# A change to a kernel

A Trainium2 kernel in Tile for eight cores. Each change is traced through the code before it is run; then its result is given, and at the end why.

## The inputs

From the reference program:

~~~python
D_MODEL = 1024
BATCH = 1
SEQ = 512
DEPTH = 2
A_HEADS = 4
A_NOPE = 64
A_ROPE = 32
A_V = 64
Q_LORA = 192
KV_LORA = 128
ROPE_THETA = 10000.0
B_HEADS = 4
B_DIM = 64
DILATED_PATTERNS = ((128, 1), (512, 4), (2048, 16))
DIL_BLOCK = 128
C_HEADS = 4
C_DIM = 64
IDX_HEADS = 8
IDX_DIM = 32
IDX_TOPK_MAX = 256
D_HEADS = 4
D_QK = 32
D_V = 64
BRANCH_WIDTH = 256
MIX_WIDTH = 4 * BRANCH_WIDTH
NUM_BUCKETS = 32
MAX_DISTANCE = 2048
BIAS_HEADS = B_HEADS + C_HEADS + D_HEADS
Q_BLOCK = 128
NEG_INF = -1e30
EPS = 1e-6
SPLIT_SIZES = (
    Q_LORA, KV_LORA, A_ROPE, BRANCH_WIDTH,
    BRANCH_WIDTH, BRANCH_WIDTH, BRANCH_WIDTH, BRANCH_WIDTH,
    BRANCH_WIDTH, BRANCH_WIDTH, BRANCH_WIDTH, IDX_HEADS * IDX_DIM, IDX_DIM, IDX_HEADS, BRANCH_WIDTH,
    2 * D_HEADS * D_QK, 2 * D_HEADS * D_QK, D_HEADS * D_V, BRANCH_WIDTH,
)
IN_COLS = sum(SPLIT_SIZES)
kernel_name = "hybrid_mla_dilated_dsa_diff_parallel_heads"
_drawn_inputs = setup_float32
def setup_float32(seed: int = 0) -> dict:
    key = jax.random.key(0)
    ks = jax.random.split(key, 12)
    nrm = jax.random.normal
    return {
        "x": nrm(ks[0], (BATCH, SEQ, D_MODEL), jnp.float32),
        "w_in": nrm(ks[1], (DEPTH, D_MODEL, IN_COLS), jnp.float32) * D_MODEL ** -0.5,
        "w_out": nrm(ks[2], (DEPTH, MIX_WIDTH, D_MODEL), jnp.float32) * MIX_WIDTH ** -0.5,
        "norm_pre": 1.0 + 0.05 * nrm(ks[3], (DEPTH, D_MODEL), jnp.float32),
        "norm_post": 1.0 + 0.05 * nrm(ks[4], (DEPTH, D_MODEL), jnp.float32),
        "mla_q_norm": 1.0 + 0.05 * nrm(ks[5], (DEPTH, Q_LORA), jnp.float32),
        "mla_kv_norm": 1.0 + 0.05 * nrm(ks[6], (DEPTH, KV_LORA), jnp.float32),
        "mla_w_uq": nrm(ks[7], (DEPTH, Q_LORA, A_HEADS * (A_NOPE + A_ROPE)), jnp.float32) * Q_LORA ** -0.5,
        "mla_w_ukv": nrm(ks[8], (DEPTH, KV_LORA, A_HEADS * (A_NOPE + A_V)), jnp.float32) * KV_LORA ** -0.5,
        "diff_lambda": 0.1 * nrm(ks[9], (DEPTH, 4, D_QK), jnp.float32),
        "diff_subln": 1.0 + 0.05 * nrm(ks[10], (DEPTH, D_V), jnp.float32),
        "rel_bias": 0.5 * nrm(ks[11], (NUM_BUCKETS, BIAS_HEADS), jnp.float32),
    }
def setup_float32(seed=0):
    import zlib
    import numpy as np
    out = dict(_drawn_inputs(seed))
    spreads = {}
    factors = {'mla_q_norm': 3.823}
    for name, (base, spread) in spreads.items():
        noise = np.random.default_rng([zlib.crc32(name.encode()), seed]).standard_normal(out[name].shape)
        drawn = base * np.exp(spread * noise) if base else spread * noise
        out[name] = jnp.asarray(drawn.astype(out[name].dtype))
    for name, factor in factors.items():
        out[name] = (out[name] * factor).astype(out[name].dtype)
    return out
def setup_inputs():
    return {k: jnp.asarray(v).astype(jnp.bfloat16) for k, v in setup_float32(0).items()}
~~~

## The kernel

This version passes the check below. Parts that the changes do not touch are left out, as marked.

~~~python
import math
import numpy as np
import ml_dtypes
from concourse import mybir
import concourse.bass as bass
ALU = mybir.AluOpType
ACT = mybir.ActivationFunctionType
AX = mybir.AxisListType.X
F32 = mybir.dt.float32
BF16 = mybir.dt.bfloat16
NEG = -1e30
EPS = 1e-6
BUCKET_START = [0, 1, 2, 3, 4, 5, 6, 7, 8, 9, 10, 11, 12, 13, 14, 15, 16, 22, 30, 40, 54, 73, 99, 134, 182, 246, 332, 450]
FL = 1024
FC = 640
NR = 4
def input_shard_spec():
    return {
        "x": (None, ("core_b", "hbm", "core_a"), None),
        "mla_w_uq": (None, None, ("core_b", "hbm")),
        "mla_w_ukv": (None, None, ("core_b", "hbm")),
    }
def _bf(a):
    return np.ascontiguousarray(a).astype(ml_dtypes.bfloat16)
def _consts():
# ... lines 26 to 31 left out
    mult = (d <= 128).astype(np.int64) + (d % 4 == 0) + (d % 16 == 0)
# ... lines 33 to 42 left out
    eye = np.eye(128, dtype=np.float32)
# ... lines 44 to 46 left out
    dup = np.tile(np.eye(64, dtype=np.float32), (2, 2))
# ... lines 48 to 77 left out
    return _bf(np.tile(cmask.reshape(8, 1, 64, 512), (1, 2, 1, 1)).reshape(1024, 512)), _bf(e), _bf(sel), _bf(np.concatenate([eye, flip, dup], 1)), rk.reshape(512, 128), rq.reshape(128, 256), small
def kernel(tc, ins, outs):
# ... lines 80 to 82 left out
    RG = [list(range(8))]
    ccm, ce, csel, ceye, crk, crq, csm = _consts()
    ccm = nc.inline_tensor(ccm, "c_cm")
    ce, csel, ceye = nc.inline_tensor(ce, "c_e"), nc.inline_tensor(csel, "c_sel"), nc.inline_tensor(ceye, "c_eye")
# ... lines 87 to 89 left out
    with (
# ... lines 91 to 99 left out
        tc.tile_pool(name="dr", bufs=1, space=bass.MemoryType.DRAM) as dr,
        tc.manual_schedule(),
    ):
        def mm_ps():
            return pmm.tile([128, 512], F32, name="mm")
        def tp_ps():
            return ptp.tile([128, 4, 128], F32, name="tp")
        def sm_ps():
            return po.tile([128, 512], F32, name="o")
        dma = nc.sync.dma_start
        adma = nc.scalar.dma_start
        def halves(t, src):
            for c in range(2):
                dma(out=t[64 * c:64 * c + 64, :], in_=src[c])
        h_sb = cst.tile([128, 512], F32, name="h_sb")
        xb = cst.tile([128, 512], BF16, name="xb")
        small = cst.tile([128, 228], F32, name="small")
        pairf = small[:, 64:192]
        epsb = small[:, 29:30]
        eye = cst.tile([128, 384], BF16, name="eye")
        ident, flip, dup = eye[:, 0:128], eye[:, 128:256], eye[:, 256:384]
        gpre, gpost = [None, None], [None, None]
        def gain(dst, src, L, nm, q):
            a = cst.tile([128, 512], BF16, name=f"{nm}{L}")
            for c in range(2):
                q(out=a[64 * c:64 * c + 64, :], in_=src[L, 512 * c:512 * c + 512].partition_broadcast(64))
            dst[L] = a
        W1, WK4, W2, WKR, WT, WUQ, WUKV, GB, GQ, WO, WC = ([None, None] for _ in range(11))
        wv = [w_in[L, :, :].rearrange("(k p) n -> p k n", p=128) for L in range(2)]
        def load_w1(L):
            w1 = wp.tile([128, 8, 296], BF16, name="w1")
            dma(out=w1[:, :, 256:296], in_=wv[L][:, :, 2656:2696])
            for i in range(2):
                dma(out=w1[:, 4 * i:4 * i + 4, 0:256], in_=wv[L][:, 4 * i:4 * i + 4, 2400:2656])
            W1[L] = w1
        def prep_w1(L):
            wk4 = wp.tile([128, 8, 4, 32], BF16, name="wk4")
            for i in range(4):
                (nc.vector if L == 0 and i % 2 else nc.gpsimd).tensor_copy(wk4[:, :, i, :], W1[L][:, :, 256:288])
            WK4[L] = wk4
        def load_w2(L):
            w2 = wp.tile([128, 8, 352], BF16, name="w2")
            for i in range(2):
                dma(out=w2[:, 4 * i:4 * i + 4, :], in_=wv[L][:, 4 * i:4 * i + 4, 0:352])
            W2[L] = w2
        def load_gq(L, q):
            gqb = wp.tile([128, 4], BF16, name="gqb")
            for i, n in ((0, 128), (1, 64)):
                q(out=gqb[0:n, i:i + 1], in_=ins["mla_q_norm"][L, 128 * i:128 * i + n].unsqueeze(1))
            q(out=gqb[:, 2:3], in_=ins["mla_kv_norm"][L, :].unsqueeze(1))
            GB[L] = gqb
        def load_sub(L):
            for c in range(2):
                dma(out=GB[L][64 * c:64 * c + 64, 3:4], in_=ins["diff_subln"][L, :].unsqueeze(1))
        def prep_w2(L):
            w2, gqb = W2[L], GB[L]
            wkr = wp.tile([128, 8, 2, 64], BF16, name="wkr")
            gp = nc.gpsimd.tensor_copy
            for c in range(2):
                gp(wkr[:, :, 0, 32 * c:32 * c + 32], w2[:, :, 320:352])
                gp(wkr[:, :, 1, 32 * c:32 * c + 16], w2[:, :, 336:352])
                gp(wkr[:, :, 1, 32 * c + 16:32 * c + 32], w2[:, :, 320:336])
            gq = wp.tile([128, 4], F32, name="gq")
            gp(gq[:, 0:1], gqb[:, 0:1])
            gp(gq[0:64, 1:2], gqb[0:64, 1:2])
            gp(gq[:, 2:3], gqb[:, 2:3])
            GQ[L], WKR[L] = gq, wkr
        def load_wt(L, blocks):
            if WT[L] is None:
                WT[L] = wp.tile([128, 8, 640], BF16, name="wt")
            for c0, blk in blocks:
                dma(out=WT[L][:, :, blk * 64:blk * 64 + 64], in_=wv[L][:, :, bass.ds(c0 + 64 * hd, 64)])
        WT_QK = ((864, 0), (3208, 1), (608, 4), (2952, 5))
        WT_VG = ((1120, 2), (3464, 3), (352, 6), (1376, 7), (3720, 8), (3720, 9))
        def load_wu(L):
            wukv = wp.tile([128, 128], BF16, name="wukv")
            dma(out=wukv[:], in_=ins["mla_w_ukv"][L, :, :])
            wuq = wp.tile([128, 2, 128], BF16, name="wuq")
            for i, n in ((0, 128), (1, 64)):
                dma(out=wuq[0:n, i, 0:96], in_=ins["mla_w_uq"][L, 128 * i:128 * i + n, :])
            WUQ[L], WUKV[L] = wuq, wukv
        def prep_wu(L):
            wuq = WUQ[L]
            for i, n in ((0, 128), (1, 64)):
                nc.gpsimd.tensor_copy(wuq[0:n, i, 96:112], wuq[0:n, i, 80:96])
                nc.gpsimd.tensor_copy(wuq[0:n, i, 112:128], wuq[0:n, i, 64:80])
            nc.gpsimd.tensor_scalar(out=GQ[L][:, 3:4], in0=GB[L][:, 3:4], scalar1=0.2 + 0.6 * math.exp(-0.3 * L), scalar2=None, op0=ALU.mult)
        def load_wc(L, kv):
            if WC[L] is None:
                WC[L] = wq.tile([128, 8, 1024], BF16, name="wc")
            wc = WC[L]
            if kv:
                for i in range(4):
                    dma(out=wc[:, 2 * i:2 * i + 2, 256:768], in_=wv[L][:, 2 * i:2 * i + 2, 1888:2400])
            else:
                for i in range(2):
                    dma(out=wc[:, 4 * i:4 * i + 4, 0:256], in_=wv[L][:, 4 * i:4 * i + 4, 1632:1888])
                    dma(out=wc[:, 4 * i:4 * i + 4, 768:1024], in_=wv[L][:, 4 * i:4 * i + 4, 2696:2952])
        def load_wo(L):
            wo = wq.tile([128, 8, 1024], BF16, name="wo")
            hdn = lambda a: w_out[L, a:a + 256, :].rearrange("(h d) n -> d h n", d=64)
            for i in range(4):
                dma(out=wo[0:64, i:i + 1, :], in_=hdn(0)[:, i:i + 1, :])
                dma(out=wo[64:128, i:i + 1, :], in_=hdn(256)[:, i:i + 1, :])
            for i in range(2):
                dma(out=wo[:, 4 + i, :], in_=w_out[L, 768 + 128 * i:896 + 128 * i, :])
                dma(out=wo[:, 6 + i, :], in_=w_out[L, 512 + 128 * i:640 + 128 * i, :])
            WO[L] = wo
        for c in range(2):
            dma(out=xb[64 * c:64 * c + 64, :], in_=x[0, :, 512 * c:512 * c + 512])
        adma(out=small[:], in_=csm[:, :])
        adma(out=eye[:], in_=ceye[:, :])
        gain(gpre, ins["norm_pre"], 0, "gpre", adma)
        load_w1(0)
        pid = nc.partition_id()
        par = pid // 4
        hd = pid % 4
        e_sb = cst.tile([35, FL + FC], BF16, name="e_sb")
        dma(out=e_sb[:, 0:FL], in_=ce[:, bass.ds(64 - 64 * par, FL)])
        dma(out=e_sb[:, FL:FL + FC], in_=ce[:, bass.ds(512 - 128 * hd - 64 * par, FC)])
        rball = cst.tile([32, 12], BF16, name="rball")
        dma(out=rball[:], in_=ins["rel_bias"][:, :])
        rb = cst.tile([35, 36], BF16, name="rb")
        load_w2(0)
        cm = cst.tile([128, 512], BF16, name="cm")
        dma(out=cm[:], in_=ccm[bass.ds(256 * hd + 128 * par, 128), :])
        rk = cst.tile([128, 2, 64], F32, name="rk")
        dma(out=rk[64:128, :, :].rearrange("p a b -> p (a b)"), in_=crk[bass.ds(128 * hd + 64 * par, 64), :])
        rq = cst.tile([128, 256], F32, name="rq")
        lamp = cst.tile([128, 2, 128], BF16, name="lamp")
        tab = cst.tile([128, 5, 512], BF16, name="tab")
        tabr = wk.tile([128, 5, 512], BF16, name="tabr")
        f_dr = dr.tile([96, 576], BF16, name="f_dr")
        ones = cst.tile([128, 128], BF16, name="ones")
        nc.vector.memset(ones[:], 1.0)
        y_send = cst.tile([128, 8, 2, 64], BF16, name="y_send")
        nc.gpsimd.memset(y_send[:], 0.0)
        nc.gpsimd.tensor_copy(h_sb[:], xb[:])
        nlam = cst.tile([128, 2], F32, name="nlam")
        yn = [None]
        prep_w1(0)
        def row_rstd(src, n):
            jk = rot.tile([128, 512], BF16, name="jk")
            st = rot.tile([128, 3], F32, name="st")
            nc.scalar.activation(jk[:], src, ACT.Square, accum_out=st[:, 0:1])
            ps = sm_ps()
            nc.tensor.matmul(ps[:, 0:1], lhsT=pairf, rhs=st[:, 0:1], start=True, stop=True)
            nc.scalar.activation(st[:, 1:2], ps[:, 0:1], ACT.Ln, bias=epsb, scale=1.0 / n)
            nc.scalar.activation(st[:, 2:3], st[:, 1:2], ACT.Exp, scale=-0.5)
            return st[:, 2:3]
        def sig1(ps_ap, n, name):
            e = rot.tile([128, 512], F32, name=name)
            nc.scalar.activation(e[:, 0:n], ps_ap, ACT.Exp, scale=-1.0)
            nc.vector.tensor_scalar(out=e[:, 0:n], in0=e[:, 0:n], scalar1=1e30, scalar2=1.0, op0=ALU.min, op1=ALU.add)
            return e[:, 0:n]
        def sig2(ev):
            nc.scalar.activation(ev, ev, ACT.Ln)
            nc.scalar.activation(ev, ev, ACT.Exp, scale=-1.0)
        def layer(L, order):
            S = {}
            w1, w2 = W1[L], W2[L]
            own = {}
            cc_ = {}
            us = wk.tile([128, 8, 64], BF16, name="us")
            kia = wk.tile([128, 8, 64], BF16, name="kia")
            ut = wk.tile([128, 8, 8, 64], BF16, name="ut")
            xs = wk.tile([128, 7, 64], BF16, name="xs")
            xall = wk.tile([128, 7, 8, 64], BF16, name="xall")
            y_all = wk.tile([128, 8, 2, 64], BF16, name="y_all")
            ukeys = [ut[:, :, k, :].rearrange("a (p j) f -> a j p f", p=2) for k in range(8)]
            utq = lambda k: ut[:, bass.ds(4 * par, 4), k, :]
            def norm():
                hv = xb if L == 0 else h_sb
                rs0 = row_rstd(hv[:], 1024)
                u = wk.tile([128, 512], BF16, name="u")
                nc.vector.scalar_tensor_tensor(out=u[:], in0=hv[:], scalar=rs0, in1=gpre[L][:], op0=ALU.mult, op1=ALU.mult)
                ut_ps = ptp.tile([128, 4, 128], BF16, name="utp", tag="tp")
                for k in range(4):
                    nc.tensor.transpose(ut_ps[:, k, :], u[:, k * 128:(k + 1) * 128], ident)
                nc.vector.tensor_copy(us[:].rearrange("a (c k) f -> a k c f", c=2), ut_ps[:].rearrange("a k (c f) -> a k c f", c=2))
            def ki():
                ip = sm_ps()
                for k in range(8):
                    nc.tensor.matmul(ip[:, 0:64], lhsT=WK4[L][:, k, :, :].rearrange("a b c -> a (b c)"), rhs=us[:, k, :], start=(k == 0), stop=(k == 7))
                kio = wk.tile([128, 64], BF16, name="kio")
                nc.vector.tensor_copy(kio[:], ip[:, 0:64])
                cx = tc.collective(replica_groups=RG, shared_outs=[kia[:], ut[:], xall[:]], sems=3)
                cc = cx.__enter__()
                i0 = cc.remote_dma_broadcast_einops(kia[:], kio[:], remote_sem=cc.sems[0], repeat="R p f -> S p R f")
                i1 = cc.remote_dma_broadcast_einops(ut[:], us[:], remote_sem=cc.sems[1], repeat="R p k f -> S p R k f")
                cc.wait_inc(cc.sems[0], i0, acquire=[kia[:]])
                cc.wait_inc(cc.sems[1], i1, acquire=[ut[:]])
                cc_["x"] = (cx, cc)
            def send_x():
                cx, cc = cc_["x"]
                inc = cc.remote_dma_broadcast_einops(xall[:], xs[:], remote_sem=cc.sems[2], repeat="R p k f -> S p k R f")
                cc.wait_inc(cc.sems[2], inc, acquire=[xall[:]])
                cx.__exit__(None, None, None)
            def open_y():
                cx = tc.collective(replica_groups=RG, shared_outs=[y_all[:]], sems=1)
                cc_["y"] = (cx, cx.__enter__())
            def send_y():
                cx, cc = cc_["y"]
                inc = cc.remote_dma_broadcast_einops(y_all[:], y_send[:], remote_sem=cc.sems[0], rearrange="R p S k f -> S p R k f")
                cc.wait_inc(cc.sems[0], inc, acquire=[y_all[:]])
                cx.__exit__(None, None, None)
            def qi():
                ip = mm_ps()
# ... lines 308 to 310 left out
                own["qi"] = wk.tile([128, 2, 64], BF16, name="qi")
                nc.scalar.copy(own["qi"][:].rearrange("a b c -> a (b c)"), ip[:, 0:128])
                wi_ps = mm_ps()
                for c in range(2):
                    for k in range(8):
                        nc.tensor.matmul(wi_ps[64 * c:64 * c + 64, 0:4], lhsT=us[:, k, :], rhs=w1[:, k, 288 + c:296:2], start=(k == 0), stop=(k == 7))
                s5 = wk.tile([128, 4], F32, name="s5")
                aw = wk.tile([128, 4], F32, name="aw")
                nc.vector.tensor_scalar(out=s5[:], in0=wi_ps[:, 0:4], scalar1=0.0, scalar2=0.5, op0=ALU.is_ge, op1=ALU.subtract)
                nc.vector.tensor_tensor(out=aw[:], in0=wi_ps[:, 0:4], in1=s5[:], op=ALU.mult)
                dg = wk.tile([128, 4, 128], BF16, name="dg")
                for i in range(4):
                    nc.vector.tensor_scalar(out=dg[:, i, :], in0=dup, scalar1=s5[:, i:i + 1], scalar2=None, op0=ALU.mult)
                own["aw"], own["dg"] = aw, dg
            def proj_own(ps, o, m, c, w, a):
                for k in range(8):
                    nc.tensor.matmul(ps[o:o + m, c:c + 64], lhsT=w[:, k, a:a + m], rhs=us[:, k, :], start=(k == 0), stop=(k == 7))
            def oa1():
                ap_ = mm_ps()
                wkr = WKR[L][:].rearrange("a k t f -> a k (t f)")
                proj_own(ap_, 0, 128, 0, w2, 192)
                proj_own(ap_, 0, 128, 64, w2, 0)
                proj_own(ap_, 0, 64, 128, w2, 128)
                proj_own(ap_, 64, 64, 128, wkr, 0)
                proj_own(ap_, 64, 64, 192, wkr, 64)
                own["ap"] = ap_
            def oa2():
                ap_ = own["ap"]
                sqx = wk.tile([128, 192], BF16, name="sqx")
                nc.scalar.activation(sqx[:], ap_[:, 0:192], ACT.Square)
                ms = sm_ps()
                nc.tensor.matmul(ms[:, 0:64], lhsT=ones[:], rhs=sqx[:, 0:64], start=True, stop=True)
                nc.tensor.matmul(ms[:, 64:128], lhsT=ones[:], rhs=sqx[:, 64:128], start=True, stop=False)
                nc.tensor.matmul(ms[:, 64:128], lhsT=ones[0:64, :], rhs=sqx[0:64, 128:192], start=False, stop=True)
                rsx = wk.tile([128, 128], F32, name="rsx")
                nc.scalar.activation(rsx[:, 0:64], ms[:, 0:64], ACT.Ln, bias=epsb, scale=1.0 / 128)
                nc.scalar.activation(rsx[:, 64:128], ms[:, 64:128], ACT.Ln, bias=epsb, scale=1.0 / 192)
                nc.scalar.activation(rsx[:], rsx[:], ACT.Exp, scale=-0.5)
                own["rsx"] = rsx
            def oa3():
                ap_, rsx, gq = own["ap"], own["rsx"], GQ[L]
                t1 = rot.tile([128, 2, 64], F32, name="t1")
                nc.vector.tensor_tensor(out=t1[64:128], in0=ap_[64:128, 128:256].rearrange("a (b c) -> a b c", b=2), in1=rk[64:128], op=ALU.mult)
                nc.vector.scalar_tensor_tensor(out=xs[:, 0, :], in0=ap_[:, 0:64], scalar=gq[:, 2:3], in1=rsx[:, 0:64], op0=ALU.mult, op1=ALU.mult)
                nc.vector.scalar_tensor_tensor(out=xs[:, 1, :], in0=ap_[:, 64:128], scalar=gq[:, 0:1], in1=rsx[:, 64:128], op0=ALU.mult, op1=ALU.mult)
                nc.vector.scalar_tensor_tensor(out=xs[0:64, 2, :], in0=ap_[0:64, 128:192], scalar=gq[0:64, 1:2], in1=rsx[0:64, 64:128], op0=ALU.mult, op1=ALU.mult)
                nc.vector.tensor_tensor(out=xs[64:128, 2, :], in0=t1[64:128, 0, :], in1=t1[64:128, 1, :], op=ALU.add)
            def oc():
                cp = mm_ps()
                for i in range(4):
                    proj_own(cp, 0, 128, 64 * i, WC[L], 256 + 128 * i)
                nc.scalar.copy(xs[:, 3:7, :].rearrange("a b c -> a (b c)"), cp[:, 0:256])
            def cq1():
                cp = mm_ps()
                for i in range(2):
                    proj_own(cp, 0, 128, 64 * i, WC[L], 128 * i)
                    proj_own(cp, 0, 128, 128 + 64 * i, WC[L], 768 + 128 * i)
                qc = wk.tile([128, 2, 64], BF16, name="qc")
                nc.scalar.mul(qc[:].rearrange("a b c -> a (b c)"), cp[:, 0:128], 0.125)
                own["qc"], own["cp"] = qc, cp
                own["sgc"] = sig1(cp[:, 128:256], 128, "sg")
            def cq2():
                sig2(own["sgc"])
                gC = wk.tile([128, 128], F32, name="gC")
                nc.vector.tensor_tensor(out=gC[:], in0=own["cp"][:, 128:256], in1=own["sgc"], op=ALU.mult)
                own["gC"] = gC
            def logits():
                kin = kia[:].rearrange("a (p j) f -> a j p f", p=2)
                rl = wk.tile([128, 4, 512], BF16, name="rl")
                for i in range(4):
                    l_ps = mm_ps()
                    for c in range(2):
                        r = 32 * ((2 * i + c) % 4)
                        nc.tensor.matmul(l_ps[64 * c:64 * c + 64, :], lhsT=own["qi"][r:r + 32, i // 2, :], rhs=kin[r:r + 32], start=True, stop=True)
                    if i % 2 == 0:
                        nc.scalar.activation(rl[:, i, :], l_ps[:], ACT.Relu, scale=own["aw"][:, i:i + 1])
                    else:
                        nc.vector.tensor_scalar(out=rl[:, i, :], in0=l_ps[:], scalar1=own["aw"][:, i:i + 1], scalar2=0.0, op0=ALU.mult, op1=ALU.max)
                own["rl"] = rl
            def score():
                sc_ps = mm_ps()
                for i in range(4):
                    nc.tensor.matmul(sc_ps[:], lhsT=own["dg"][:, i, :], rhs=own["rl"][:, i, :], start=(i == 0), stop=(i == 3))
                own["sc_ps"] = sc_ps
            T = {}
            def init():
                sc_ps = own["sc_ps"]
                sc = wk.tile([128, 512], F32, name="sc")
                scb = wk.tile([128, 512], BF16, name="scb")
                mx = wk.tile([128, 4], F32, name="mx")
# ... lines 401 to 404 left out
                dk = wk.tile([128, 16], F32, name="dk")
                nc.vector.tensor_scalar(out=dk[:], in0=small[:, 0:16], scalar1=mx[:, 2:3], scalar2=None, op0=ALU.mult)
                th = rot.tile([128, 3], F32, name="th")
                nc.vector.tensor_scalar(out=th[:], in0=dk[:, 0:3], scalar1=mx[:, 1:2], scalar2=None, op0=ALU.add)
                T.update(lo=mx[:, 1:2], th=th, dk=dk, sc=sc, scb=scb)
            def rc_(i):
                th, scb, dk, lo = T["th"], T["scb"], T["dk"], T["lo"]
                ct = rot.tile([128, 3], F32, name="ct")
                ja = rot.tile([128, 512], BF16, name="ja")
                nc.scalar.activation(ja[:], scb[:], ACT.Sign, scale=-1.0, bias=th[:, 2:3], accum_out=ct[:, 2:3])
                for c in range(2):
                    jd = rot.tile([128, 512], BF16, name="jd")
                    nc.vector.tensor_scalar(out=jd[:], in0=scb[:], scalar1=th[:, c:c + 1], scalar2=None, op0=ALU.is_lt, op1=ALU.add, accum_out=ct[:, c:c + 1])
                pre = rot.tile([128, 4], F32, name="pre")
                if i < NR - 1:
                    nc.vector.tensor_scalar(out=pre[:, 0:3], in0=dk[:, 4 * i + 4:4 * i + 7], scalar1=lo, scalar2=None, op0=ALU.add)
                else:
                    nc.vector.tensor_tensor(out=pre[:, 0:1], in0=dk[:, 4 * i + 3:4 * i + 4], in1=lo, op=ALU.add)
                gg = rot.tile([128, 3], BF16, name="gg")
                nc.vector.tensor_tensor(out=gg[:], in0=ct[:], in1=small[:, 16:19], op=ALU.is_le)
                n_ps = sm_ps()
                for c in range(3):
                    nc.tensor.matmul(n_ps[:, 0:1], lhsT=dup, rhs=gg[:, c:c + 1], start=(c == 0), stop=(c == 2))
                T.update(pre=pre, n=n_ps)
            def rt_(i):
                pre, n_ps, dk, lo = T["pre"], T["n"], T["dk"], T["lo"]
                dl = dk[:, 4 * i + 3:4 * i + 4]
                th = rot.tile([128, 3], F32, name="th")
                if i < NR - 1:
                    nc.vector.scalar_tensor_tensor(out=th[:], in0=n_ps[:, 0:1].to_broadcast([128, 3]), scalar=dl, in1=pre[:, 0:3], op0=ALU.mult, op1=ALU.add)
                    lo2 = rot.tile([128, 1], F32, name="lo")
                    nc.vector.scalar_tensor_tensor(out=lo2[:], in0=n_ps[:, 0:1], scalar=dl, in1=lo, op0=ALU.mult, op1=ALU.add)
                    T["lo"] = lo2[:]
                else:
                    nc.vector.scalar_tensor_tensor(out=th[:, 0:1], in0=n_ps[:, 0:1], scalar=dl, in1=pre[:, 0:1], op0=ALU.mult, op1=ALU.add)
                T["th"] = th
            def f1():
                hb = wk.tile([128, 512], BF16, name="hb")
                gc = wk.tile([128, 1], F32, name="gc")
                nc.vector.tensor_scalar(out=hb[:], in0=T["scb"][:], scalar1=T["th"][:, 0:1], scalar2=None, op0=ALU.is_ge, op1=ALU.add, accum_out=gc[:])
                yy = wk.tile([128, 512], F32, name="yy")
                nc.vector.scalar_tensor_tensor(out=yy[:], in0=hb[:], scalar=-3e38, in1=T["sc"][:], op0=ALU.mult, op1=ALU.add)
                zz = rot.tile([128, 8], F32, name="zz")
                nc.vector.tensor_scalar(out=zz[:], in0=small[:, 20:28], scalar1=gc[:], scalar2=127.5, op0=ALU.add, op1=ALU.is_ge)
                T.update(yy=yy, zz=zz)
            def f2():
                m8 = rot.tile([128, 8], F32, name="m8")
                nc.vector.max(out=m8[:], in_=T["yy"][:])
                nc.vector.scalar_tensor_tensor(out=m8[:], in0=T["zz"][:], scalar=3.2e38, in1=m8[:], op0=ALU.mult, op1=ALU.add)
                nc.vector.match_replace(out=T["yy"][:], in_to_replace=m8[:], in_values=T["yy"][:], imm_value=-3e38)
            def f3():
                msk = wk.tile([128, 512], BF16, name="msk")
                nc.vector.tensor_scalar(out=msk[:].rearrange("a (p j f) -> a j p f", p=2, j=4), in0=T["yy"][:].rearrange("a (j p f) -> a j p f", p=2, j=4), scalar1=-2e38, scalar2=NEG, op0=ALU.is_gt, op1=ALU.mult)
                own["msk"] = msk
            k_bd = wk.tile([128, 512], BF16, name="k_bd")
            q_bd = wk.tile([128, 256], BF16, name="q_bd")
            gate = wk.tile([128, 512], F32, name="gate")
            def keys(nm, a, k0, k1):
                if k0 == 0:
                    own[nm] = mm_ps()
                for k in range(k0, k1):
                    nc.tensor.matmul(own[nm][:], lhsT=WT[L][:, k, a:a + 128], rhs=ukeys[k], start=(k == 0), stop=(k == 7))
            def kb2():
                keys("kb", 0, 4, 8)
                nc.scalar.copy(k_bd[:], own["kb"][:])
            def qb():
                ps = mm_ps()
                for k in range(8):
                    nc.tensor.matmul(ps[:, 0:256], lhsT=WT[L][:, k, 256:384], rhs=utq(k), start=(k == 0), stop=(k == 7))
                nc.scalar.activation(q_bd[:], ps[:, 0:256], ACT.Identity, scale=small[:, 28:29])
            def vb2():
                keys("vb", 128, 4, 8)
                vt = wk.tile([128, 512], BF16, name="vt")
                nc.scalar.copy(vt[:], own["vb"][:])
                own["vt"] = vt
            def vb3():
                t_ps = ptp.tile([128, 4, 128], BF16, name="vtp", tag="tp")
                for j in range(4):
                    nc.tensor.transpose(t_ps[:, j, :], own["vt"][:, j * 128:(j + 1) * 128], ident)
                v = wk.tile([128, 4, 128], BF16, name="v_bd")
                nc.vector.tensor_copy(v[:], t_ps[:])
                own["v_bd"] = v
            def g1():
                ps = mm_ps()
                for i, a in enumerate((384, 512)):
                    for k in range(8):
                        nc.tensor.matmul(ps[:, 256 * i:256 * i + 256], lhsT=WT[L][:, k, a:a + 128], rhs=utq(k), start=(k == 0), stop=(k == 7))
                own["g"] = ps
                own["sg"] = sig1(ps[:], 512, "sg")
            def g2():
                sig2(own["sg"])
                nc.vector.tensor_tensor(out=gate[:], in0=own["g"][:], in1=own["sg"], op=ALU.mult)
            def softmax(s_ps, n, bias, l_ap, pr):
                s_sb = rot.tile([128, 512], F32, name="s_sb")
                nm = rot.tile([128, 1], F32, name="nm")
                nc.vector.tensor_tensor_reduce(out=s_sb[:, 0:n], in0=s_ps[:, 0:n], in1=bias, scale=-1.0, scalar=3e38, op0=ALU.add, op1=ALU.min, accum_out=nm[:])
                nc.scalar.activation(pr[:, 0:n], s_sb[:, 0:n], ACT.Exp, scale=-1.0, bias=nm[:], accum_out=l_ap)
            PR, LL, RR = {}, {}, {}
            def sm(b, t):
                q, k, br = {"B": (q_bd[0:64], k_bd[0:64], 1), "D": (q_bd[64:96], k_bd[64:96], 2), "E": (q_bd[96:128], k_bd[96:128], 2),
                            "A": (own.get("q_a"), own.get("k_a"), 0)}[b]
                if t == 0:
                    PR[b] = wk.tile([128, 768], BF16, name="pr" + b)
                    LL[b] = wk.tile([128, 2], F32, name="l" + b)
                    RR[b] = wk.tile([128, 2], F32, name="r" + b)
                n = 256 * (t + 1)
                s_ps = mm_ps()
                nc.tensor.matmul(s_ps[:, 0:n], lhsT=q[:, t * 128:(t + 1) * 128], rhs=k[:, 0:n], start=True, stop=True)
                softmax(s_ps, n, tab[:, br, 512 - n:512], LL[b][:, t:t + 1], PR[b][:, 256 * t:256 * t + n])
            def rec(b):
                nc.vector.reciprocal(RR[b][:], LL[b][:])
                if b == "E":
                    nc.vector.tensor_scalar(out=RR[b][:], in0=RR[b][:], scalar1=nlam[:, L:L + 1], scalar2=None, op0=ALU.mult)
            def diag(r_ap):
                d = rot.tile([128, 128], BF16, name="diag", bufs=4)
                nc.gpsimd.tensor_scalar(out=d[:], in0=ident, scalar1=r_ap, scalar2=None, op0=ALU.mult)
                return d
            PT = {}
            own["o"] = None
            def wa(bs, t):
                n = 2 * (t + 1)
                t_ps = tp_ps()
# ... lines 527 to 530 left out
                pt = rot.tile([128, 4, 128], BF16, name="pt", bufs=3)
# ... lines 532 to 536 left out
            def wb(bs, t):
                if own["o"] is None:
                    own["o"] = pout.tile([128, 512], F32, name="ops")
                n = 2 * (t + 1)
                v = {"A": lambda j: own["v_a"][:, j, :], "B": lambda j: own["v_bd"][:, j, 0:64], "DE": lambda j: own["v_bd"][:, j, 64:128]}[bs]
                c0 = 128 * t + (256 if bs == "DE" else 0)
                for j in range(n):
                    for o in {"A": (0,), "B": (64,), "DE": (0, 64)}[bs]:
                        nc.tensor.matmul(own["o"][o:o + 64, c0:c0 + 128], lhsT=v(j), rhs=PT[bs, t][:, j, :], start=(j == 0), stop=(j == n - 1))
            def dn1():
                sqd = rot.tile([64, 256], BF16, name="sqd")
                nc.scalar.activation(sqd[:], own["o"][0:64, 256:512], ACT.Square)
                ms = mm_ps()
                nc.tensor.matmul(ms[:, 0:256], lhsT=ones[0:64, :], rhs=sqd[:], start=True, stop=True)
                rs = rot.tile([128, 256], F32, name="rs")
                nc.scalar.activation(rs[:], ms[:, 0:256], ACT.Ln, bias=epsb, scale=1.0 / 64)
                nc.scalar.activation(rs[:], rs[:], ACT.Exp, scale=-0.5)
                nc.gpsimd.tensor_tensor(out=rs[:], in0=rs[:], in1=gate[:, 256:512], op=ALU.mult)
                own["rs"] = rs
            def dn2():
                nc.vector.scalar_tensor_tensor(out=y_send[:, bass.ds(4 * par, 4), 1, :], in0=own["o"][:, 256:512].rearrange("a (j f) -> a j f", j=4), scalar=GQ[L][:, 3:4], in1=own["rs"][:].rearrange("a (j f) -> a j f", j=4), op0=ALU.mult, op1=ALU.mult)
            def yab():
                nc.vector.tensor_tensor(out=y_send[:, bass.ds(4 * par, 4), 0, :], in0=own["o"][:, 0:256].rearrange("a (j f) -> a j f", j=4), in1=gate[:, 0:256].rearrange("a (j f) -> a j f", j=4), op=ALU.mult)
            def ka():
                k_a = wk.tile([128, 512], BF16, name="k_a")
                nc.gpsimd.tensor_copy(k_a[64:128, :].rearrange("a (h p x) -> a h p x", h=2, p=2), xall[64:128, 2, :, :].rearrange("a (p h b) f -> a h p (b f)", p=2, h=2))
                ps = mm_ps()
                nc.tensor.matmul(ps[0:64, :], lhsT=WUKV[L][:, 0:64], rhs=xall[:, 0, :, :].rearrange("a (p h b) f -> a h p (b f)", p=2, h=2), start=True, stop=True)
                nc.scalar.copy(k_a[0:64, :], ps[0:64, :])
                own["k_a"] = k_a
            def qa():
                q_a = wk.tile([128, 256], BF16, name="q_a")
                ps = mm_ps()
                for i, n in ((0, 128), (1, 64)):
                    nc.tensor.matmul(ps[:, 0:256], lhsT=WUQ[L][0:n, i, 0:128], rhs=xall[0:n, 1 + i, bass.ds(4 * par, 4), :], start=(i == 0), stop=(i == 1))
                nc.vector.tensor_tensor(out=q_a[64:128, :], in0=ps[64:128, 0:256], in1=rq[64:128, :], op=ALU.mult)
                nc.scalar.mul(q_a[0:64, :], ps[0:64, 0:256], 96 ** -0.5)
                own["q_a"] = q_a
            def va():
                v_a = wk.tile([128, 4, 64], BF16, name="v_a")
                ps = mm_ps()
                for j, r0 in enumerate((0, 4, 2, 6)):
                    nc.tensor.matmul(ps[:, j * 64:(j + 1) * 64], lhsT=xall[:, 0, r0:r0 + 2, :].rearrange("a b f -> a (b f)"), rhs=WUKV[L][:, 64:128], start=True, stop=True)
                nc.scalar.copy(v_a[:].rearrange("p a b -> p (a b)"), ps[:, 0:256])
                own["v_a"] = v_a
            def vc(g):
                t_ps = ptp.tile([128, 4, 128], BF16, name="vtp", tag="tp")
                for j in range(4):
                    nc.tensor.transpose(t_ps[:, j, :], xall[:, 5 + g, 2 * j:2 * j + 2, :].rearrange("a b f -> a (b f)"), ident)
                v = wk.tile([128, 4, 128], BF16, name=f"vc{g}")
                nc.vector.tensor_copy(v[:], t_ps[:])
                own[f"vc{g}"] = v
            def cs1(g):
                s_ps = mm_ps()
                for c in range(2):
                    nc.tensor.matmul(s_ps[64 * c:64 * c + 64, :], lhsT=own["qc"][64 * c:64 * c + 64, g, :], rhs=xall[64 * c:64 * c + 64, 3 + g, :, :], start=True, stop=False)
                nc.tensor.matmul(s_ps[:], lhsT=ident, rhs=own["msk"][:], start=False, stop=True)
                if g == 0:
                    own["prC"] = wk.tile([128, 2, 512], BF16, name="prC")
                    own["lc"] = wk.tile([128, 4], F32, name="lc")
                    own["yC"] = wk.tile([128, 2, 64], BF16, name="yC")
                softmax(s_ps, 512, tab[:, 3 + g, :], own["lc"][:, g:g + 1], own["prC"][:, g, :])
            def cs2(g):
                nc.vector.reciprocal(own["lc"][:, 2 + g:3 + g], own["lc"][:, g:g + 1])
                d = rot.tile([128, 128], BF16, name="diagc")
                nc.vector.tensor_scalar(out=d[:], in0=ident, scalar1=own["lc"][:, 2 + g:3 + g], scalar2=None, op0=ALU.mult)
                t_ps = tp_ps()
                for j in range(4):
                    nc.tensor.matmul(t_ps[:, j, :], lhsT=own["prC"][:, g, 128 * j:128 * j + 128], rhs=d[:], start=True, stop=True)
                pt = rot.tile([128, 4, 128], BF16, name="pt", bufs=3)
# ... lines 607 to 612 left out
            def cs3(g):
                oc_ = mm_ps()
                for j in range(4):
                    for c in range(2):
                        nc.tensor.matmul(oc_[64 * c:64 * c + 64, 0:64], lhsT=own[f"vc{g}"][:, j, 64 * c:64 * c + 64], rhs=PT["C", g][:, j, 64 * c:64 * c + 64], start=(j == 0), stop=(j == 3))
                nc.vector.tensor_tensor(out=own["yC"][:, g, :], in0=oc_[:, 0:64], in1=own["gC"][:, 64 * g:64 * g + 64], op=ALU.mult)
            def outp(i0, i1):
                if i0 == 0:
                    yq = wk.tile([128, 6, 64], BF16, name="yq")
                    nc.vector.tensor_copy(yq[:, 0:4, :], y_all[:, bass.ds(4 * par, 4), 0, :])
                    for c in range(2):
                        a = slice(64 * c, 64 * c + 64)
                        cp = nc.vector.tensor_copy if c else nc.scalar.copy
                        cp(yq[a, 4:6, :], y_all[a, bass.ds(4 * par, 4), 1, :].rearrange("a (i t) f -> a t i f", t=2)[:, c])
                    own["yq"] = yq
                    own["ops"] = pout.tile([128, 512], F32, name="ops")
                for i in range(i0, i1):
                    for c in range(2):
                        nc.tensor.matmul(own["ops"][64 * c:64 * c + 64, :], lhsT=own["yq"][:, i, :] if i < 6 else own["yC"][:, i - 6, :], rhs=WO[L][:, i, 512 * c:512 * c + 512], start=(i == 0), stop=(i == 7))
            def post():
                rs2 = row_rstd(own["ops"][:], 1024)
                y = wk.tile([128, 512], F32, name="yn")
                nc.vector.scalar_tensor_tensor(out=y[:], in0=own["ops"][:], scalar=rs2, in1=gpost[L][:], op0=ALU.mult, op1=ALU.mult)
                if L == 0:
                    nc.vector.tensor_tensor(out=h_sb[:], in0=h_sb[:], in1=y[:], op=ALU.add)
                yn[0] = y
            def tabf():
# ... lines 640 to 643 left out
                f_sb = cst.tile([96, 576], BF16, name="f_sb")
# ... lines 645 to 650 left out
                nc.scalar.copy(f_sb[:, 0:512], fp[0:96, 0:512])
                adma(out=f_dr[:], in_=f_sb[:])
            def gath(c):
                v = f_dr[:]
                for j in range(2):
                    if not c:
                        src = bass.AP(v.tensor, v.offset + 32 * j * 576, [[1, 64], [576, 3], [1, 512]])
                        dma(out=tabr[64 * j:64 * j + 64, 0:3, :], in_=src)
                    else:
                        src = bass.AP(v.tensor, v.offset + (64 + j) * 576, [[1, 64], [2 * 576, 2], [1, 512]])
                        dma(out=tabr[64 * j:64 * j + 64, 3:5, :], in_=src)
            def tb(b):
                fp = mm_ps()
                nc.tensor.matmul(fp[:], lhsT=flip, rhs=tabr[:, b, :], start=True, stop=True)
                if b in (1, 2):
                    nc.scalar.copy(tab[:, b, :], fp[:])
                elif b == 0:
                    for h in range(2):
                        nc.scalar.copy(tab[:, 0, 256 * h:256 * h + 256].rearrange("a (p b f) -> a b p f", p=2, b=2),
                                       fp[:, 256 * h:256 * h + 256].rearrange("a (b p f) -> a b p f", p=2, b=2))
                else:
                    nc.scalar.copy(tab[:, b, :].rearrange("a (p j f) -> a j p f", p=2, j=4), fp[:].rearrange("a (j p f) -> a j p f", p=2, j=4))
            def lam():
                for M in range(2):
                    li = 0.8 - 0.6 * math.exp(-0.3 * M)
                    pr = rot.tile([128, 2, 32], F32, name="lpr")
                    sm_ = rot.tile([128, 2], F32, name="lsm")
                    lv = lamp[:, M, :].rearrange("p (a b c) -> p a b c", a=2, b=2)
                    nc.vector.tensor_tensor(out=pr[:], in0=lv[:, :, 0, :], in1=lv[:, :, 1, :], op=ALU.mult)
                    nc.vector.tensor_reduce(out=sm_[:], in_=pr[:], axis=AX, op=ALU.add)
                    nc.scalar.activation(sm_[:], sm_[:], ACT.Exp)
                    nc.vector.tensor_tensor(out=nlam[:, M:M + 1], in0=sm_[:, 1:2], in1=sm_[:, 0:1], op=ALU.subtract)
                    nc.vector.tensor_scalar(out=nlam[:, M:M + 1], in0=nlam[:, M:M + 1], scalar1=-li, scalar2=None, op0=ALU.add)
            def ld1():
                load_wu(0)
                load_wc(0, True)
            def ld2():
                gath(False)
                load_wt(0, WT_QK)
                gath(True)
                load_wt(0, WT_VG)
                load_wc(0, False)
                dma(out=rq[64:128, :], in_=crq[bass.ds(64 * par, 64), :])
                load_sub(0)
                dma(out=lamp[:].rearrange("p a b -> p (a b)"), in_=ins["diff_lambda"][:, :, :].flatten().partition_broadcast(128))
                load_wo(0)
                gain(gpost, ins["norm_post"], 0, "gpost", dma)
                gain(gpre, ins["norm_pre"], 1, "gpre", dma)
                load_w1(1)
                load_w2(1)
                load_gq(1, dma)
                load_sub(1)
                load_wt(1, WT_QK + WT_VG)
                load_wu(1)
                gain(gpost, ins["norm_post"], 1, "gpost", dma)
            def ld3():
                load_wc(1, True)
                load_wc(1, False)
            def ld4():
                load_wo(1)
            def pw2():
                prep_w2(L)
            def pwu():
                prep_wu(L)
            def gqld():
                load_gq(0, adma)
            F = dict(norm=norm, ki=ki, qi=qi, oa1=oa1, oa2=oa2, oa3=oa3, oc=oc, X=send_x, cq1=cq1, cq2=cq2, logits=logits, score=score, init=init,
                     f1=f1, f2=f2, f3=f3, kb1=lambda: keys("kb", 0, 0, 4), kb2=kb2, qb=qb, vb1=lambda: keys("vb", 128, 0, 4), vb2=vb2, vb3=vb3,
                     g1=g1, g2=g2, dn1=dn1, dn2=dn2, yab=yab, ka=ka, qa=qa, va=va, Yo=open_y, Y=send_y, post=post, tabf=tabf, lam=lam,
                     o6=lambda: outp(0, 6), o8=lambda: outp(6, 8), ld1=ld1, ld2=ld2, ld3=ld3, ld4=ld4, pw2=pw2, pwu=pwu, gqld=gqld)
            for i in range(NR):
                F[f"r{i}c"] = lambda i=i: rc_(i)
                F[f"r{i}t"] = lambda i=i: rt_(i)
            for b in "ABDE":
                F["R" + b] = lambda b=b: rec(b)
                for t in range(2):
                    F[f"{b}{t}"] = lambda b=b, t=t: sm(b, t)
            for bs in ("A", "B", "DE"):
                for t in range(2):
                    F[f"wa{bs}{t}"] = lambda bs=bs, t=t: wa(bs, t)
                    F[f"wb{bs}{t}"] = lambda bs=bs, t=t: wb(bs, t)
            for g in range(2):
                F[f"vc{g}"] = lambda g=g: vc(g)
                for i, f in enumerate((cs1, cs2, cs3)):
                    F[f"C{i + 1}{g}"] = lambda g=g, f=f: f(g)
            for b in range(5):
                F[f"tb{b}"] = lambda b=b: tb(b)
            for s in order.split():
                F[s]()
        layer(0, '''
            norm gqld ki ld1 pw2 qi tabf ld2 logits score init
            r0c oa1 r0t oa2
            r1c oc r1t oa3 X pwu
            r2c kb1 r2t kb2
            r3c qb tb1 r3t f1 tb2
            B0 B1 D0 D1 f2 E0 E1 RB RD lam RE
            Yo ka qa va vb1 tb0 f3 vb2 g1 vb3 A0 A1 waB0 waB1 g2 tb3 wbB0 wbB1 waDE0 waDE1 cq1 wbDE0 wbDE1 RA waA0 dn1 waA1 wbA0 wbA1 yab dn2 Y
            ld3 cq2 tb4 vc0 vc1 C10 C11 C20 C30 C21 o6 C31 o8 post
        ''')
        prep_w1(1)
        prep_w2(1)
        prep_wu(1)
        layer(1, '''
            norm ki ld4 qi oa1 oa2 oa3 oc X cq1 logits kb1 cq2 score kb2 init
            r0c qb r0t
            r1c B0 B1 vb1 r1t
            r2c D0 D1 vb2 RB r2t
            r3c E0 E1 vb3 waB0 RD r3t
            f1 g1 Yo waB1 RE wbB0 ka wbB1 qa f2 waDE0 va g2 A0 waDE1 A1 f3 wbDE0 wbDE1 RA waA0 dn1 waA1 vc0 wbA0 wbA1 yab dn2 Y
            vc1 C10 C11 C20 C30 C21 o6 C31 o8 post
        ''')
        yn = yn[0]
        for q in range(2):
            cs = slice(256 * q, 256 * q + 256)
            ho = wk.tile([128, 256], BF16, name=f"ho{q}")
            nc.vector.tensor_tensor(out=ho[:], in0=h_sb[:, cs], in1=yn[:, cs], op=ALU.add)
            hall = wk.tile([128, 8, 256], BF16, name=f"hall{q}", tag="ut" if q else "xall")
            with tc.collective(replica_groups=RG, shared_outs=[hall[:]], sems=1) as cc:
                (recv,) = cc.sems
                inc = cc.remote_dma_broadcast_einops(hall[:], ho[:], remote_sem=recv, repeat="R p f -> S p R f")
                cc.wait_inc(recv, inc, acquire=[hall[:]])
            for p in range(2):
                for c in range(2):
# ... lines 774 to 777 left out
~~~

## The check

Each version is built for the chip and then run in the instruction-level simulator with its race detector on. The run must end, and the outputs must be finite and agree with the reference within bounds. A version can fail by a data race, a semaphore race, a deadlock, NaN or inf, wrong values, a read of memory that it has not written, or a refusal by the build. The simulator fills memory that was never written with NaN and refuses most reads of bytes that still belong to an earlier tile. Tile gives a tile its slot at its first write; tiles of one tag take their slots in the order in which the code first writes them, while other ready work may be reordered; a deadlock over slots is found when the kernel is built.

## Change 1, to the kernel above

~~~diff
--- before.py
+++ after.py
@@ -207,9 +207,9 @@
             WO[L] = wo
         for c in range(2):
             dma(out=xb[64 * c:64 * c + 64, :], in_=x[0, :, 512 * c:512 * c + 512])
+        gain(gpre, ins["norm_pre"], 0, "gpre", nc.gpsimd.dma_start)
         adma(out=small[:], in_=csm[:, :])
-        adma(out=eye[:], in_=ceye[:, :])
-        gain(gpre, ins["norm_pre"], 0, "gpre", adma)
+        dma(out=eye[:], in_=ceye[:, :])
         load_w1(0)
         pid = nc.partition_id()
         par = pid // 4
@@ -227,6 +227,9 @@
         dma(out=rk[64:128, :, :].rearrange("p a b -> p (a b)"), in_=crk[bass.ds(128 * hd + 64 * par, 64), :])
         rq = cst.tile([128, 256], F32, name="rq")
         lamp = cst.tile([128, 2, 128], BF16, name="lamp")
+        dma(out=lamp[:].rearrange("p a b -> p (a b)"), in_=ins["diff_lambda"][:, :, :].flatten().partition_broadcast(128))
+        load_gq(0, dma)
+        load_sub(0)
         tab = cst.tile([128, 5, 512], BF16, name="tab")
         tabr = wk.tile([128, 5, 512], BF16, name="tabr")
         f_dr = dr.tile([96, 576], BF16, name="f_dr")
@@ -286,10 +289,12 @@
                 cx = tc.collective(replica_groups=RG, shared_outs=[kia[:], ut[:], xall[:]], sems=3)
                 cc = cx.__enter__()
                 i0 = cc.remote_dma_broadcast_einops(kia[:], kio[:], remote_sem=cc.sems[0], repeat="R p f -> S p R f")
+                cc.wait_inc(cc.sems[0], i0, acquire=[kia[:]])
+                cc_["x"] = (cx, cc)
+            def send_u():
+                cx, cc = cc_["x"]
                 i1 = cc.remote_dma_broadcast_einops(ut[:], us[:], remote_sem=cc.sems[1], repeat="R p k f -> S p R k f")
-                cc.wait_inc(cc.sems[0], i0, acquire=[kia[:]])
                 cc.wait_inc(cc.sems[1], i1, acquire=[ut[:]])
-                cc_["x"] = (cx, cc)
             def send_x():
                 cx, cc = cc_["x"]
                 inc = cc.remote_dma_broadcast_einops(xall[:], xs[:], remote_sem=cc.sems[2], repeat="R p k f -> S p k R f")
@@ -338,6 +343,9 @@
                 ap_ = own["ap"]
                 sqx = wk.tile([128, 192], BF16, name="sqx")
                 nc.scalar.activation(sqx[:], ap_[:, 0:192], ACT.Square)
+                own["sqx"] = sqx
+            def oa2b():
+                sqx = own["sqx"]
                 ms = sm_ps()
                 nc.tensor.matmul(ms[:, 0:64], lhsT=ones[:], rhs=sqx[:, 0:64], start=True, stop=True)
                 nc.tensor.matmul(ms[:, 64:128], lhsT=ones[:], rhs=sqx[:, 64:128], start=True, stop=False)
@@ -359,6 +367,9 @@
                 cp = mm_ps()
                 for i in range(4):
                     proj_own(cp, 0, 128, 64 * i, WC[L], 256 + 128 * i)
+                own["ocp"] = cp
+            def oc2():
+                cp = own["ocp"]
                 nc.scalar.copy(xs[:, 3:7, :].rearrange("a b c -> a (b c)"), cp[:, 0:256])
             def cq1():
                 cp = mm_ps()
@@ -517,7 +528,7 @@
                     nc.vector.tensor_scalar(out=RR[b][:], in0=RR[b][:], scalar1=nlam[:, L:L + 1], scalar2=None, op0=ALU.mult)
             def diag(r_ap):
                 d = rot.tile([128, 128], BF16, name="diag", bufs=4)
-                nc.gpsimd.tensor_scalar(out=d[:], in0=ident, scalar1=r_ap, scalar2=None, op0=ALU.mult)
+                nc.vector.tensor_scalar(out=d[:], in0=ident, scalar1=r_ap, scalar2=None, op0=ALU.mult)
                 return d
             PT = {}
             own["o"] = None
@@ -551,9 +562,9 @@
                 rs = rot.tile([128, 256], F32, name="rs")
                 nc.scalar.activation(rs[:], ms[:, 0:256], ACT.Ln, bias=epsb, scale=1.0 / 64)
                 nc.scalar.activation(rs[:], rs[:], ACT.Exp, scale=-0.5)
-                nc.gpsimd.tensor_tensor(out=rs[:], in0=rs[:], in1=gate[:, 256:512], op=ALU.mult)
                 own["rs"] = rs
             def dn2():
+                nc.vector.tensor_tensor(out=own["rs"][:], in0=own["rs"][:], in1=gate[:, 256:512], op=ALU.mult)
                 nc.vector.scalar_tensor_tensor(out=y_send[:, bass.ds(4 * par, 4), 1, :], in0=own["o"][:, 256:512].rearrange("a (j f) -> a j f", j=4), scalar=GQ[L][:, 3:4], in1=own["rs"][:].rearrange("a (j f) -> a j f", j=4), op0=ALU.mult, op1=ALU.mult)
             def yab():
                 nc.vector.tensor_tensor(out=y_send[:, bass.ds(4 * par, 4), 0, :], in0=own["o"][:, 0:256].rearrange("a (j f) -> a j f", j=4), in1=gate[:, 0:256].rearrange("a (j f) -> a j f", j=4), op=ALU.mult)
@@ -683,16 +694,18 @@
                     nc.vector.tensor_scalar(out=nlam[:, M:M + 1], in0=nlam[:, M:M + 1], scalar1=-li, scalar2=None, op0=ALU.add)
             def ld1():
                 load_wu(0)
+                WC[0] = wq.tile([128, 8, 1024], BF16, name="wc")
+                nc.vector.memset(WC[0][:, 0, 256:258], 0.0)
                 load_wc(0, True)
             def ld2():
                 gath(False)
                 load_wt(0, WT_QK)
                 gath(True)
+            def ld2b():
+                nc.vector.memset(WT[0][:, 0, 128:130], 0.0)
                 load_wt(0, WT_VG)
                 load_wc(0, False)
                 dma(out=rq[64:128, :], in_=crq[bass.ds(64 * par, 64), :])
-                load_sub(0)
-                dma(out=lamp[:].rearrange("p a b -> p (a b)"), in_=ins["diff_lambda"][:, :, :].flatten().partition_broadcast(128))
                 load_wo(0)
                 gain(gpost, ins["norm_post"], 0, "gpost", dma)
                 gain(gpre, ins["norm_pre"], 1, "gpre", dma)
@@ -712,12 +725,10 @@
                 prep_w2(L)
             def pwu():
                 prep_wu(L)
-            def gqld():
-                load_gq(0, adma)
             F = dict(norm=norm, ki=ki, qi=qi, oa1=oa1, oa2=oa2, oa3=oa3, oc=oc, X=send_x, cq1=cq1, cq2=cq2, logits=logits, score=score, init=init,
                      f1=f1, f2=f2, f3=f3, kb1=lambda: keys("kb", 0, 0, 4), kb2=kb2, qb=qb, vb1=lambda: keys("vb", 128, 0, 4), vb2=vb2, vb3=vb3,
                      g1=g1, g2=g2, dn1=dn1, dn2=dn2, yab=yab, ka=ka, qa=qa, va=va, Yo=open_y, Y=send_y, post=post, tabf=tabf, lam=lam,
-                     o6=lambda: outp(0, 6), o8=lambda: outp(6, 8), ld1=ld1, ld2=ld2, ld3=ld3, ld4=ld4, pw2=pw2, pwu=pwu, gqld=gqld)
+                     o6=lambda: outp(0, 6), o8=lambda: outp(6, 8), ld1=ld1, ld2=ld2, ld3=ld3, ld4=ld4, pw2=pw2, pwu=pwu, U=send_u, oa2b=oa2b, oc2=oc2, ld2b=ld2b)
             for i in range(NR):
                 F[f"r{i}c"] = lambda i=i: rc_(i)
                 F[f"r{i}t"] = lambda i=i: rt_(i)
@@ -738,20 +749,19 @@
             for s in order.split():
                 F[s]()
         layer(0, '''
-            norm gqld ki ld1 pw2 qi tabf ld2 logits score init
-            r0c oa1 r0t oa2
-            r1c oc r1t oa3 X pwu
-            r2c kb1 r2t kb2
-            r3c qb tb1 r3t f1 tb2
-            B0 B1 D0 D1 f2 E0 E1 RB RD lam RE
-            Yo ka qa va vb1 tb0 f3 vb2 g1 vb3 A0 A1 waB0 waB1 g2 tb3 wbB0 wbB1 waDE0 waDE1 cq1 wbDE0 wbDE1 RA waA0 dn1 waA1 wbA0 wbA1 yab dn2 Y
-            ld3 cq2 tb4 vc0 vc1 C10 C11 C20 C30 C21 o6 C31 o8 post
+            norm ki ld1 pw2 U qi tabf ld2 lam logits oa1 oa2 score oa2b init
+            r0c oc oa3 r0t
+            r1c oc2 X pwu ld2b r1t
+            r2c tb1 tb2 r2t
+            r3c kb1 kb2 qb r3t f1 Yo ka qa va tb0
+            f2 A0 A1 B0 B1 RA waA0 f3 waA1 D0 D1 vb1 E0 E1 vb2 RB waB0 waB1 vb3 RD RE wbA0 wbA1 waDE0 wbB0 wbB1 waDE1 g1 wbDE0 wbDE1 dn1 g2 yab dn2 Y
+            ld3 tb3 tb4 cq1 vc0 vc1 C10 C11 cq2 C20 C30 C21 o6 C31 o8 post
         ''')
         prep_w1(1)
         prep_w2(1)
         prep_wu(1)
         layer(1, '''
-            norm ki ld4 qi oa1 oa2 oa3 oc X cq1 logits kb1 cq2 score kb2 init
+            norm ki U ld4 qi oa1 oa2 oa2b oa3 oc oc2 X cq1 logits kb1 cq2 score kb2 init
             r0c qb r0t
             r1c B0 B1 vb1 r1t
             r2c D0 D1 vb2 RB r2t
~~~

### Trace

1. Hunks in order.
 - The startup queues change: `gpre` goes to `nc.gpsimd.dma_start` and `eye` to sync.
 - `lamp`, `load_gq(0, dma)` and `load_sub(0)` move before layer 0.
 - `ki` splits: the `ut` broadcast on `sems[1]` becomes `send_u` (U).
 - `oa2` splits at `sqx`, and `oc` splits at PSUM tile `cp` (tag mm).
 - `diag` moves from GpSimd to Vector. The multiply of `rs` by `gate` moves from `dn1` to Vector in `dn2`.
 - `ld1` creates `WC[0]` and memsets columns 256:258. `ld2` splits, and `ld2b` memsets `WT[0]` columns 128:130.
 - The dictionary and both order strings change. No new tile name or size appears.

2. Startup. Are the moved loads legal and complete?
 - `gain` issues two plain bf16 broadcasts, with no cast, transpose or accumulate. The Trainium skill allows plain DMAs from GpSimd, so the queue is legal.
 - `eye` is written whole before `norm` uses `ident`.
 - `load_gq(0, dma)` sets `GB[0]` before `load_sub(0)` indexes it, so there is no None subscript. `load_sub` writes column 3 in two halves of 64 partitions.
 - Column 1 of partitions 64..127 stays unwritten, but `prep_w2` copies only `gqb[0:64, 1:2]` and `oa3` reads only `gq[0:64, 1:2]`.
 - `lamp` is 2 x 128 = 256 columns; the source is 2 x 4 x 32 = 256. `lam` in the new order reads it after its DMA, tracked through the tile.

3. The collective. Old order: send i0, send i1, wait 0, wait 1. New: send i0, `cc.wait_inc(cc.sems[0], i0, acquire=[kia[:]])`, then in U send i1 and wait on sems[1].
 - Could a core wait on kia before peers send? Every core issues its own i0 before its wait 0, and i0 reads only `kio`. No cycle among cores follows.
 - Could increments mix? `kia`, `ut` and `xall` use sems 0, 1 and 2, one send each.
 - `cc_["x"]` is set in `ki` before U and X read it.
 - Both orders contain `ki`, `U`, `X` in that sequence, so `__exit__` follows all three, and `Yo` opens after X.
 - `utq` and `ukeys` are first read in `kb1`/`qb` in both layers, after U's acquire. `logits` reads only `kia`.

4. The added memsets.
 - `nc.vector.memset(WC[0][:, 0, 256:258], 0.0)`: the tile has the same pool, shape and name as in `load_wc`. `load_wc(0, True)` then finds it set and DMAs 256:768 for all k in four pieces; the first piece (k 0..1) overwrites the two zeros. The overlap is on one tile, so the write order is tracked.
 - `WT[0][:, 0, 128:130]`: QK blocks 0, 1, 4, 5 cover 0:128 and 256:384, disjoint from it. VG block 2 covers 128:192 and overwrites the zeros. VG's 2, 3, 6, 7, 8, 9 complete the ten blocks.
 - Readers: `oc` reads 256:768 of `WC[0]`, after `ld1`. `vb1` (128:256), `g1` (384:640) and `cq1` (the other `wc` columns) all come after `ld2b`. `kb1` and `qb` read only QK columns.
 - `rq` loads in `ld2b`, before `qa`.

5. Split functions, layer 0.
 - `oa1 oa2 score oa2b`: `sqx` is written by the ScalarE Square and handed over through `own["sqx"]`. `rsx` is finished in `oa2b`, before `oa3`.
 - `oc oa3 r0t r1c oc2 X`: `xs` gets blocks 0..2 in `oa3` and 3..6 in `oc2`, so X sends all seven. `xs[64:128, 2]` comes from `t1` and `xs[0:64, 2]` from `ap_`, scaled by `gq` and `rsx`.
 - `pw2` precedes `oa1` (WKR) and `oa3` (GQ); `pwu` precedes `qa` and `dn2`.
 - mm tiles alive at `oc`: `ap_`, `cp`, and `sc_ps` until `init` has read it (init is partly left out). `ap_` dies in `oa3`, which waits on no later PE work. The `n_ps` of `r0c` and `r1c` has no other `sm_ps` request between it and its `rt_`.

6. Attention order, layer 0.
 - `tb1 tb2` precede B, D, E; `tb0` precedes A0; `ka qa va` precede A0 and `wbA0`; `kb2 qb` precede B0. RE reads `nlam` after `lam`.
 - `vb3` precedes `wbB0`, the first `v_bd` reader. `tb3 tb4`, `cq1`, `f3` precede C10.
 - `dn1` now runs before `g2`; would it read an unwritten `gate`? Its multiply has left, and `dn2`, after `g2`, holds it. `yab` is later too.
 - `own["o"]`: each `wb` call finishes its column group before the next starts. DE interleaves partitions 0:64 and 64:128, different quadrants. By the Trainium skill a `first_mm` clears bits per bank and quadrant, not data, so finished groups survive.

7. Tag pt, `bufs=3`. Order: waA0, waA1, waB0, waB1, vb3, RD, RE, wbA0. Four tiles are requested before the first reader.
 - A0, A1, B0 take three slots. B1's copy waits for A0's release, which is `wbA0` on PE.
 - Does `wbA0` depend on that copy? PE issues B1's matmuls, vb3's four transposes, then `wbA0`, which reads `own["v_a"]` and `PT["A", 0]`, both earlier. The stalled copy is not an input.
 - vb3 needs a tp slot. If ptp had one buffer, B1's `t_ps` would hold it and close a cycle; with two, B0's freed slot serves. The ptp count is left out. The lines of `wa` that issue the copy are left out as well, so the engine is not named.
 - After that, `wbA0 wbA1` free two, DE0 takes one, `wbB0 wbB1` free two, DE1 takes one. The sequence drains.

8. Tag wc. `ld3` now comes before `cq1`, which still reads `WC[0]`. If wq has one buffer, WC[1]'s DMAs wait on sync until `cq1` finishes on PE. `cq1` needs `us` and `WC[0]`, both already complete, and nothing printed in the rest of layer 0 is on sync. The next sync work is `ld4`. No cycle.

9. Vector substitutions. `diag` has one SBUF tensor input and a pointer scalar, both starting at partition 0, written to bf16 SBUF: legal. `rs` times `gate` has two F32 SBUF inputs in the same quadrant with `rs` in place and unshifted: legal. In layer 1, `g2` runs well before `dn2`.

10. cq1/cq2 in layer 0: `cp` lives across C10 and C11, and softmax releases those `s_ps` tiles without needing `cq2`. `gC` is written in `cq2` before `C30`. Layer 1 gains only `U`, `oa2b` and `oc2`, each directly after its first half.

11. Weighing. No printed line leaves an unwritten read, an unordered access or a mixed semaphore. The riskiest new access is the fourth live pt tile, closed by `wbA0`'s reads of `own["v_a"]` and `PT["A", 0]` not depending on the stalled copy. It leaves a slot deadlock possible only if ptp holds one buffer. The forecast is a pass.

Verdict before the run: it passes the check (chance of passing: 80 in 100).

### Result

The version passed the check.

## Why change 1 passed

A near version read memory that it had not written, or went out of bounds:

~~~text
concourse.bass_interp.WorkerFailure: Worker process crashed during simulation: 1 (exit code 1), 2 (exit code 1), 3 (exit code 1), 4 (exit code 1), 5 (exit code 1), 6 (exit code 1), 7 (exit code 1), 8 (exit code 1)
Worker 1 raised RuntimeError: Attempt to read data for sbuf tensor gqb_164 (id: 20) accessed memory that's uninitialized
(The other workers' errors are in this exception's `raised`, and on stderr.)
~~~

From that version to this one:

~~~diff
--- before.py
+++ after.py
@@ -230,4 +230,5 @@
         dma(out=lamp[:].rearrange("p a b -> p (a b)"), in_=ins["diff_lambda"][:, :, :].flatten().partition_broadcast(128))
         load_gq(0, dma)
+        load_sub(0)
         tab = cst.tile([128, 5, 512], BF16, name="tab")
         tabr = wk.tile([128, 5, 512], BF16, name="tabr")
@@ -706,5 +707,4 @@
                 load_wc(0, False)
                 dma(out=rq[64:128, :], in_=crq[bass.ds(64 * par, 64), :])
-                load_sub(0)
                 load_wo(0)
                 gain(gpost, ins["norm_post"], 0, "gpost", dma)
~~~

The weak place is column 3 of `gqb`. `load_gq` fills columns 0, 1 (partitions 0 to 63 only) and 2; only `load_sub` writes `GB[L][64 * c:64 * c + 64, 3:4]`. `prep_wu` reads `GB[L][:, 3:4]` in its `nc.gpsimd.tensor_scalar`. The layer 0 order has `X pwu ld2b`, so `pwu` comes before `ld2b`.

The near version kept `load_sub(0)` in `ld2b`, after that read. No earlier write of column 3 existed to be ordered before it, and the run stopped on `gqb_164`, uninitialized. The message names the tensor, not the instruction; `pwu` in layer 0 is the only printed reader that fits, since the repair moves only `load_sub(0)`, the columns that `prep_w2` reads were already loaded and layer 1 runs `load_sub(1)` before `prep_wu(1)`.

This version puts `load_sub(0)` directly after `load_gq(0, dma)`, before layer 0, so the write is traced first and Tile makes the read wait. In the earlier passing kernel `load_sub(0)` sat in `ld2`, which its order ran in the first line, well before `pwu`.

The rule, from the code and the message: every byte of a tile that a checked read covers (the simulator checks most reads) needs a write earlier in the traced order. Its behaviour on a chip was not run.

The trace in hindsight. The forecast was right. Step 2 recorded that `load_sub` writes column 3 and cleared column 1's unwritten half, but no step tied column 3 to its reader. Step 5 placed "`pwu` precedes `qa` and `dn2`", the consumers of `WUQ` and `GQ`, and skipped `pwu`'s own input, so the decisive risk was covered only by chance.
Step 3 is false in "before its wait 0": `cc.wait_inc` by default executes nothing and holds no engine; later accesses to `kia` wait.
Step 7 hung on the unprinted ptp buffer count, and step 5 on the left-out part of `init`, while step 8 found no cycle even with one wq buffer; the pass settles that no slot deadlock arises here.

To carry over. When a change reorders named stages or splits a load function, check each reader's every operand column against the write that must now be traced before it, including the inputs of preparation steps such as `prep_wu`.
